# A change to a kernel

A Trainium2 kernel in raw Bass. Each change is traced through the code before it is run; then its result is given, and at the end why.

## The inputs

From the reference program:

~~~python
D_MODEL = 1024
BATCH = 1
SEQ = 256
DEPTH = 2
N_MEM = 256
EPS = 1e-6
ROPE_THETA = 10000.0
ATT_HEADS = 8
ATT_KV_HEADS = 2
ATT_HEAD_DIM = D_MODEL // ATT_HEADS
IDX_HEADS = 4
IDX_DIM = 64
TOPK_MAX = 256
Q_BLOCK = 128
GDN_HEADS = 8
GDN_DK = 128
GDN_DV = 128
CONV_K = 4
CHUNK = 64
XATT_HEADS = 4
XATT_HEAD_DIM = D_MODEL // XATT_HEADS
FF_DIM = -(-8 * D_MODEL // (3 * 256)) * 256
A_Q = ATT_HEADS * ATT_HEAD_DIM
A_KV = ATT_KV_HEADS * ATT_HEAD_DIM
I_Q = IDX_HEADS * IDX_DIM
I_K = IDX_DIM
I_W = IDX_HEADS
B_QK = GDN_HEADS * GDN_DK
B_V = GDN_HEADS * GDN_DV
B_QKV = 2 * B_QK + B_V
B_A = GDN_HEADS
B_B = GDN_HEADS
G_A = A_Q
G_B = B_V
IN_SPLITS = (A_Q, A_KV, A_KV, I_Q, I_K, I_W, B_QKV, B_A, B_B, G_A, G_B)
IN_COLS = A_Q + 2 * A_KV + I_Q + I_K + I_W + B_QKV + B_A + B_B + G_A + G_B
kernel_name = "hybrid_dsa_gdn_parallel_block"
_drawn_inputs = setup_inputs
def setup_inputs(seed: int = 0) -> dict:
    key = jax.random.key(seed)
    ks = jax.random.split(key, 24)
    f32 = jnp.float32
    def dense(k, shape, fan_in):
        return jax.random.normal(k, shape, f32) * (fan_in ** -0.5)
    def gain(k):
        return 1.0 + 0.02 * jax.random.normal(k, (DEPTH, D_MODEL), f32)
    x = jax.random.normal(ks[0], (BATCH, SEQ, D_MODEL), f32)
    mem = jax.random.normal(ks[1], (BATCH, N_MEM, D_MODEL), f32)
    offsets = jax.random.randint(ks[2], (BATCH, 1), 0, 1024, dtype=jnp.int32)
    positions = offsets + jnp.arange(SEQ, dtype=jnp.int32)[None, :]
    dt = jnp.exp(jax.random.uniform(ks[6], (DEPTH, GDN_HEADS), f32,
                                    jnp.log(0.001), jnp.log(0.1)))
    return {
        "x": x,
        "mem": mem,
        "positions": positions,
        "norm_mix_pre": gain(ks[3]),
        "w_in": dense(ks[4], (DEPTH, D_MODEL, IN_COLS), D_MODEL),
        "conv_w": 0.5 * jax.random.normal(ks[5], (DEPTH, CONV_K, B_QKV), f32),
        "a_log": jnp.log(jax.random.uniform(ks[7], (DEPTH, GDN_HEADS), f32, 1.0, 16.0)),
        "dt_bias": dt + jnp.log(-jnp.expm1(-dt)),
        "gdn_norm": 1.0 + 0.02 * jax.random.normal(ks[8], (DEPTH, GDN_DV), f32),
        "w_out": dense(ks[9], (DEPTH, A_Q, D_MODEL), A_Q),
        "norm_mix_post": gain(ks[10]),
        "norm_x_pre": gain(ks[11]),
        "norm_mem": gain(ks[12]),
        "w_xq": dense(ks[13], (DEPTH, D_MODEL, D_MODEL), D_MODEL),
        "w_xkv": dense(ks[14], (DEPTH, D_MODEL, 2 * D_MODEL), D_MODEL),
        "w_xo": dense(ks[15], (DEPTH, D_MODEL, D_MODEL), D_MODEL),
        "norm_x_post": gain(ks[16]),
        "norm_ffn_pre": gain(ks[17]),
        "w_gu": dense(ks[18], (DEPTH, D_MODEL, 2 * FF_DIM), D_MODEL),
        "w_down": dense(ks[19], (DEPTH, FF_DIM, D_MODEL), FF_DIM),
        "norm_ffn_post": gain(ks[20]),
    }
def setup_inputs(seed=0):
    import zlib
    import numpy as np
    out = dict(_drawn_inputs(seed))
    spreads = {}
    factors = {'norm_x_pre': 3.009, 'norm_x_post': 2.948, 'norm_ffn_post': 3.622}
    for name, (base, spread) in spreads.items():
        noise = np.random.default_rng([zlib.crc32(name.encode()), seed]).standard_normal(out[name].shape)
        drawn = base * np.exp(spread * noise) if base else spread * noise
        out[name] = __import__('jax').numpy.asarray(drawn.astype(out[name].dtype))
    for name, factor in factors.items():
        out[name] = (out[name] * factor).astype(out[name].dtype)
    return out
~~~

## The kernel

This version passes the check below. Parts that the changes do not touch are left out, as marked.

~~~python
from contextlib import ExitStack
import numpy as np
import concourse.bass as bass
from concourse import mybir
ALU = mybir.AluOpType
ACT = mybir.ActivationFunctionType
AX_X = mybir.AxisListType.X
F32 = mybir.dt.float32
F32R = mybir.dt.float32r
BF16 = mybir.dt.bfloat16
I32 = mybir.dt.int32
P = 128
D = 1024
KT = D // P
S = 256
TILES = S // P
DEPTH = 2
# ... lines 18 to 25 left out
X_DH = D // X_HEADS
FF = -(-8 * D // (3 * 256)) * 256
FF_BLOCKS = FF // P
NEG = -1.0e30
TAKEN = -3.0e38
SIZES = dict(q=HEADS * DH, k=KV_HEADS * DH, v=KV_HEADS * DH, iq=IDX_HEADS * IDX_DIM, ik=IDX_DIM, iw=IDX_HEADS,
             bq=D, bk=D, bv=D, ba=G_HEADS, bb=G_HEADS, ga=D, gb=D)
# ... lines 33 to 38 stand in the diff
    first, more = layer == 0, layer + 1 < DEPTH
    return (
        (both("xk", 0, 1) + [("xk", 2, 0)] if first else both("xk", 1, 2))
        + both("iq", 0) + [("small", 0, 0)] + both("k", 0) + both("v", 0) + both("q", *range(4))
        + both("bk", *range(4)) + both("bq", *range(4)) + both("bv", *range(4)) + both("ga", *range(4)) + both("gb", *range(4))
        + ([("xk", 2, 1)] if first else []) + both("xk", 3) + both("xv", 0) + [("xv", 1, 0)]
# ... lines 45 to 48 left out
        + [step for i in range(FF_SLOTS) for step in both("gate", i) + both("up", i) + (both("down", i - 1) if i else [])]
        + both("down", FF_SLOTS - 1)
    )
ORDER = [(layer,) + key for layer in range(DEPTH) for key in stream_of(layer)]
FIRST_AT = [sum(key[0] < layer for key in ORDER) for layer in range(DEPTH + 1)]
RAWS, HIGHS = 5, 4
TOTAL = len(ORDER)
HALF_AT = {key: n for n, key in enumerate(ORDER)}
BLOCK = 32
# ... lines 58 to 82 left out
        self.after = {}
        self.layer = 0
class Steps:
    def __init__(self, plan, sem, name):
        self.plan, self.sem, self.name, self.count = plan, sem, name, 0
    def mark(self, what):
        self.count += 1
        self.plan.marks[self.name, self.plan.layer, what] = self.count
        return 1
    def at(self, layer, what):
        return self.sem, self.plan.marks.get((self.name, layer, what), 1)
def program(nc, plan, x_in, mem_in, pos_in, weights, params, pre_gains, post_gains, consts, consts_b, m_dram, t_dram, out):
    with ExitStack() as ctx:
        top = [SBUF_START]
        def sb(name, cols, dt=F32, at=None, skip=0):
            start = top[0] if at is None else places[at.name] + 4 * skip
            t = nc.alloc_sbuf_tensor_at(f"sb_{name}", [P, cols], dt, offset=start, align_bytes=32)
            places[t.name] = start
            size = -(-cols * (2 if dt == BF16 else 4) // 32) * 32
            top[0] = max(top[0], start + size)
            assert top[0] <= SBUF_END, top[0]
            return t
        places = {}
        def steps(name):
            return Steps(plan, ctx.enter_context(nc.semaphore(name)), name)
        def sem(name):
            return ctx.enter_context(nc.semaphore(name))
        raw_t = sb("raw", RAWS * HALF)
        low_t = sb("low", RAWS * HALF, F32R, raw_t)
        high_t = sb("high", HIGHS * HALF, F32R)
        x_t = sb("x", TILES * D)
        mem_feat_t = sb("mem_feat", D * TILES)
        kx_t = sb("kx", D * TILES)
        vx_t = sb("vx", D * TILES)
        rope_t = sb("rope_tables", 4 * S)
# ... lines 118 to 126 stand in the diff
        th_t = sb("th", 1024)
        sq_t = sb("sq", 1024)
        decay_t = sb("decay", 2048)
        attn_t = sb("attn", 2048)
        m_t = sb("m", 2048)
        ra_t = sb("region_a", 2048)
        rb_t = sb("region_b", 2048)
        rc_t = sb("region_c", 1024)
        kd_t = sb("k_rope", KV_HEADS * S)
        v_t = sb("v", KV_HEADS * S)
        selb_t = sb("sel_bias", TILES * S, BF16, conv_t, 2 * D * TILES)
        pre_gain_t = sb("pre_gain", D, F32, gates_t, 3 * D)
        mem_high_t = sb("mem_high", D * TILES, F32R, conv_t, 2 * D * TILES)
        mem_low_t = sb("mem_low", D * TILES, F32R)
        tiny_t = sb("tiny", 480)
        after_t = sb("after", P, F32R)
        g_round_t = sb("g_round", 16, F32R)
        g_high_t, g_low_t = sb("g_high", 2048, F32R, vx_t), sb("g_low", 2048, F32R, attn_t)
        gain_t = sb("post_gain", D, F32, rc_t)
        y_high_t, y_low_t = sb("y_high", D * TILES, F32R, rb_t), sb("y_low", D * TILES, F32R, decay_t)
        ox_high_t, ox_low_t = sb("ox_high", D * TILES, F32R, attn_t), sb("ox_low", D * TILES, F32R, m_t)
        ff_t = sb("ff", 2 * 3 * 512, F32R, gates_t)
        psum = ctx.enter_context(nc.psum_tensor("psum", [P, 8, 512], F32))
        raw, high, low = (t[:, :].rearrange("p (r n) -> p r n", n=HALF) for t in (raw_t, high_t, low_t))
# ... lines 151 to 157 stand in the diff
        ff = tuple(ff_t[:, n:n + 3 * 512].rearrange("p (r k t) -> p r k t", r=3, k=2) for n in (0, 3 * 512))
        vx = vx_t[:, :].rearrange("p (c d) -> p c d", c=TILES)
        rope = rope_t[:, :].rearrange("p (w t) -> p w t", w=4)
        ident = const_t[:, C_IDENT:C_IDENT + P]
        after = const_t[:, C_AFTER:C_AFTER + P]
        upto = const_t[:, C_UPTO:C_UPTO + P]
# ... lines 164 to 171 left out
        th = th_t[:, :].rearrange("p (b n) -> p b n", b=2)
        sq = sq_t[:, :].rearrange("p (b n) -> p b n", b=2)
# ... lines 174 to 177 left out
        idx_val = ra_t[:, 1024:1536].rearrange("p (c s) -> p c s", c=TILES)
        iq = rb_t[:, 0:512].rearrange("p (b t) -> p b t", b=2)
        ik = rb_t[:, 512:768]
        small_feat = rb_t[0:TOKENWISE, 768:1024]
        rope_tmp = rc_t[:, 0:1024].rearrange("p (b n) -> p b n", b=2)
        p1 = ra_t[:, :].rearrange("p (h s) -> p h s", h=HEADS)
# ... lines 184 to 189 stand in the diff
        pt1 = rc_t[:, :].rearrange("p (h t) -> p h t", h=HEADS)
        prod = rc_t[:, :].rearrange("p (g h n) -> p g h n", g=4, h=4)
        g_upto = tuple(t[:, :].rearrange("p (c h n) -> p c h n", c=TILES, h=G_HEADS) for t in (g_high_t, g_low_t))
        g_round = g_round_t[:, :].rearrange("p (c h) -> p c h", c=TILES)
        rhs = grp(vx_t)
        m_block = vx_t[0:SOLVERS, 1024:2048].rearrange("p (j i) -> p j i", j=BLOCK)
        t_block = sq_t[0:SOLVERS, :].rearrange("p (j i) -> p j i", j=BLOCK)
        t_block_low = sq_t[SOLVERS:2 * SOLVERS, :].rearrange("p (i j) -> p i j", i=BLOCK)
        t_psum = psum[0:SOLVERS, 5:7, :].rearrange("p b (j i) -> p (b j) i", i=BLOCK)
        t_diagonal = psum[0:SOLVERS, 5:7, :].rearrange("p b n -> p (b n)")[:, 0::BLOCK + 1]
        ss_psum = psum[:, 7, 0:32].rearrange("p (c b) -> p c b", c=TILES)
        t_tmp = y_t[0:SOLVERS, 1024:1280]
        own = y_t[:, 1280:1792].rearrange("p (h n) -> p h n", h=4)
        v_new = grp(decay_t)
        k_dec = h_t[:, 0:1024].rearrange("p (h n) -> p h n", h=G_HEADS)
        state = h_t[:, 1024:2048].rearrange("p (h n) -> p h n", h=G_HEADS)
# ... lines 206 to 248 left out
        slots = steps("slots")
# ... lines 250 to 263 left out
        act_ff = steps("act_ff")
# ... lines 265 to 271 left out
        dve_ff = steps("dve_ff")
# ... lines 273 to 282 left out
        def bank(what):
            return psum[:, plan.banks.get((plan.layer, what), 0), :]
        angles = y_t[:, 2 * S:6 * S].rearrange("p (w t) -> p w t", w=4)
# ... lines 286 to 288 left out
        def mem_turned(k):
            return psum[:, 4 + k // 2, (k % 2) * S:(k % 2 + 1) * S]
        def junk(c):
            return (sq_t, th_t)[c][:, :]
        def y_tile(c):
            return psum[:, 4 + 2 * c:6 + 2 * c, :].rearrange("p b n -> p (b n)")
        def cols(ap, n):
            m = ap.shape[-1]
# ... lines 297 to 302 stand in the diff
                if n >= HIGHS:
                    act.wait_ge(slots.sem, n - HIGHS + 1)
                nc.scalar.activation(high[:, n % HIGHS, :], raw[:, n % RAWS, :], ACT.Copy).then_inc(high_ready, 1)
                done[0] = n + 1
        def lows(eng, done, upto, mine):
            for n in range(done[0], min(upto, TOTAL)):
# ... lines 309 to 313 left out
        def vector_low(n):
            layer, part, i, b = ORDER[n]
            if layer + 1 == DEPTH and part in ("gate", "up") and i == 0:
                return True
            if part == "gate" and i == 0:
                return b == 0
            if part in ("gate", "up", "down") and i not in (3, 4, 5):
# ... lines 321 to 330 left out
        def ahead(what, extra):
            return plan.after.get((plan.layer, what), 0) + extra
        block = ctx.enter_context(nc.Block())
        @block.sync
        def _(sp):
            for c in range(TILES):
                sp.dma_start(mem_block(kx_t)[:, c, :], mem_in[c * P:(c + 1) * P]).then_inc(mem_loaded[c], 16)
            for n in range(RAWS):
                sp.dma_start(raw[:, n, :], weights[n]).then_inc(raw_loaded[n], 16)
                if n == 2:
                    sp.dma_start(x, x_in.rearrange("(c p) d -> p c d", p=P)).then_inc(x_loaded, 16)
                    sp.dma_start(y_t[:, 0:S].bitcast(I32), pos_in.broadcast_to([P, S])).then_inc(pos_loaded, 16)
            sp.dma_start(const_t[:, N_FIRST:], consts[:, N_FIRST:]).then_inc(masks_loaded, 16)
            sp.dma_start(constb_t[:, :], consts_b).then_inc(masks_loaded, 16)
            for n in range(RAWS, TOTAL):
                sp.wait_ge(slots.sem, n - RAWS + 1)
                sp.dma_start(raw[:, n % RAWS, :], weights[n]).then_inc(raw_loaded[n % RAWS], 16)
            for c in range(TILES):
                for half in range(2):
                    part = slice(512 * half, 512 * half + 512)
                    sp.wait_ge(x_ready, 2 * TILES * DEPTH + 2 * c + half + 1)
# ... lines 352 to 354 left out
        def _(pe):
# ... lines 356 to 365 left out
            for layer in range(DEPTH):
# ... lines 367 to 370 left out
                def mark(done, what):
                    plan.after[layer, what] = used[0]
                    return done.mark(what)
                def claim(what, reader, banks=range(7), turns=True):
                    b = min(banks, key=lambda b: ((b - turn[0]) % 8))
                    if turns:
                        turn[0] = (b + 1) % 8
                    if b in last:
                        pe.wait_ge(*last[b][0].at(layer, last[b][1]))
                    last[b] = reader
                    plan.banks[layer, what] = b
                    return psum[:, b, :]
                def weights_here(n):
                    assert n == used[0]
                    used[0] = n + 1
                    pe.wait_ge(low_ready[n % RAWS], n // RAWS + 1)
                    return high[:, n % HIGHS, :], low[:, n % RAWS, :]
# ... lines 388 to 393 left out
                def wide_half(o, n, act, waits={}):
                    w = weights_here(n)
                    for k in range(KT):
                        if k in waits:
                            pe.wait_ge(*waits[k])
                        mm = product(o, pick(w, lambda t: t[:, k * P:(k + 1) * P]), pick(act, lambda t: t[:, k, :]), k == 0, k == KT - 1)
                    return mm
                def wide(key, act, reader, banks=range(7), waits={}):
                    o = claim(key, reader, banks)
# ... lines 403 to 408 stand in the diff
                def tall(part, i, act, outs, halves=range(2), waits={}):
                    for b in halves:
                        if b in waits:
                            pe.wait_ge(*waits[b])
                        w = weights_here(HALF_AT[layer, part, i, b])
                        for c in range(TILES):
                            for k2 in range(2):
                                k = 4 * (i % 2) + 2 * b + k2
                                mm = product(outs[c], pick(act, lambda t: t[:, k, c * P:(c + 1) * P]),
                                             pick(w, lambda t: t[:, k2 * 512:(k2 + 1) * 512]), k == 0, k == KT - 1)
                            if c == 0 and i == 3 and b == 1:
                                mm.then_inc(pe_out.sem, mark(pe_out, part))
                        mm.then_inc(slots.sem, mark(slots, (part, i) if b else ((part, i), "first")))
                def tall_end(part, i, act, outs):
                    w = []
                    for c in range(TILES):
                        for b in range(2):
                            if c == 0:
                                w.append(weights_here(HALF_AT[layer, part, i, b]))
                            for k2 in range(2):
                                k = 4 * (i % 2) + 2 * b + k2
                                mm = product(outs[c], pick(act, lambda t: t[:, k, c * P:(c + 1) * P]),
                                             pick(w[b], lambda t: t[:, k2 * 512:(k2 + 1) * 512]), k == 0, k == KT - 1)
                            if c == 1:
                                mm.then_inc(slots.sem, mark(slots, (part, i) if b else ((part, i), "first")))
                        if c == 0:
                            mm.then_inc(pe_out.sem, mark(pe_out, part))
                def two_by_tile(part, act, outs):
                    w = []
                    for c in range(TILES):
                        for i in (2, 3):
                            for b in range(2):
# ... lines 441 to 446 left out
                                if c == 1:
                                    mm.then_inc(slots.sem, mark(slots, (part, i) if b else ((part, i), "first")))
# ... lines 449 to 481 left out
                pe.wait_ge(*dve_part.at(layer, ("h_low", "mix", 1, 0)))
                wide(("iq", 0), h, (dve_rope, "iq"), (4,), waits={4: dve_part.at(layer, ("h_low", "mix", 1, 1))})
                o = claim(("small", 0), (dve_rope, "ik"), (5,))
                wide_half(o[:, 0:S], HALF_AT[layer, "small", 0, 0], h).then_inc(slots.sem, mark(slots, ("small", 0)))
# ... lines 486 to 492 left out
                for b in range(2):
# ... lines 494 to 500 left out
                    mm.then_inc(slots.sem, mark(slots, ("v", 0) if b else ("v", "first")))
# ... lines 502 to 545 left out
                def squares(j):
                    pe.wait_ge(*act_conv.at(layer, ("sq", j)))
# ... lines 548 to 639 left out
                def memory_steps(n):
                    for s in range(steps_done[0], steps_done[0] + n):
# ... lines 642 to 649 left out
                        if half == 0:
                            pe.wait_ge(mem_high_ready, KT * (2 * layer + 1) + k + 1)
# ... lines 652 to 654 left out
                        if k == KT - 1:
                            mm.then_inc(slots.sem, mark(slots, {("xk", 3, 0): (("xk", 3), "first"), ("xk", 3, 1): ("xk", 3)}.get(key, key)))
# ... lines 657 to 678 left out
                for hf in range(2):
                    pe.wait_ge(*dve_gdn.at(layer, ("t_low", 32, hf)))
                    for p in range(2):
                        what = ("t_up", 32, hf, p)
                        o = claim(what, (act_gdn, what), narrow)
                        for n in range(8):
                            g, i, first = 2 * hf + n // 4, n % 4, 2 * BLOCK * p
# ... lines 686 to 792 left out
                pe.wait_ge(*dve_part.at(layer, ("h_low", "x", 1, 0)))
# ... lines 794 to 853 left out
                if layer + 1 < DEPTH:
                    next_done, next_at = [0], [claim(("nk", 0), (act_copy, ("nk", 0)), (2,)), None]
                    def next_keys(n):
                        for s in range(next_done[0], next_done[0] + n):
# ... lines 858 to 860 left out
                            if half == 0:
                                pe.wait_ge(mem_low_ready, KT * (layer + 1) + k + 1)
                            mm = product(next_at[0][:, half * S:(half + 1) * S], pick(next_at[1], lambda t: t[:, k * P:(k + 1) * P]),
                                         pick(mem_gain, lambda t: t[:, k, :]), k == 0, k == KT - 1)
                            if k == KT - 1:
                                mm.then_inc(slots.sem, mark(slots, ("nk", 0) if half else (("nk", 0), "first")))
# ... lines 867 to 869 left out
                def down(i):
                    pe.wait_ge(*dve_part.at(layer, ("ff_low", i)))
                    for k in range(2):
# ... lines 873 to 877 left out
                        mm.then_inc(slots.sem, mark(slots, ("down", i) if k else (("down", i), "first")))
                def down_end(i):
                    pe.wait_ge(*dve_part.at(layer, ("ff_low", i)))
                    w = []
                    for c in range(TILES):
                        for half in range(2):
                            for k in range(2):
# ... lines 885 to 888 left out
                                if c == 1 and half == 1:
                                    mm.then_inc(slots.sem, mark(slots, ("down", i) if k else (("down", i), "first")))
                            if (c, half) != (1, 1):
                                mm.then_inc(pe_out.sem, mark(pe_out, ("down", c, half)))
                def first_slot():
                    gate_up = {}
                    w = {}
                    def turned(c):
# ... lines 897 to 928 left out
                    for b in range(2):
                        pe.wait_ge(*dve_part.at(layer, ("h_low", "ffn", 0, b)))
# ... lines 931 to 938 left out
                    for b in range(2):
# ... lines 940 to 942 left out
                        pe.wait_ge(*dve_part.at(layer, ("h_low", "ffn", 1, b)))
                        four("gate", 1, b, 1, 0).then_inc(slots.sem, mark(slots, ("gate", 0) if b else (("gate", 0), "first")))
                    weights_here(HALF_AT[layer, "up", 0, 1])
                    four("up", 0, 1, 0, 1)
                    for b in range(2):
                        four("up", 1, b, 0, 0)
                        four("up", 1, b, 0, 1)
                        four("up", 1, b, 1, 0).then_inc(slots.sem, mark(slots, ("up", 0) if b else (("up", 0), "first")))
                def ff_transposes():
                    what = ("ff_t", 0)
                    pe.wait_ge(*dve_ff.at(layer, ("ff", 0)))
                    o = claim(what, (dve_part, ("ff_low", 0)), range(4))
                    for k in range(2):
                        for c in range(TILES):
                            tr = pe.transpose(o[:, k * S + c * P:k * S + (c + 1) * P], ff_tok[:, c * 256 + k * P:c * 256 + (k + 1) * P], ident)
                    tr.then_inc(pe_t.sem, mark(pe_t, what))
                def first_gate():
                    o = claim(("gate", 0), (dve_ff, ("silu", 0)), range(4))
                    n = HALF_AT[layer, "gate", 0, 0]
# ... lines 962 to 967 left out
                    weights_here(n)
                    for k in range(KT):
                        pe.matmul(o[:, 0:S], w[1][:, k * P:(k + 1) * P], h[0][:, k, :], start=False, stop=False)
                    for half in range(2):
                        pe.wait_ge(*dve_part.at(layer, ("h_low", "ffn", 1, half)))
                        for k in range(4 * half, 4 * half + 4):
                            mm = pe.matmul(o[:, 0:S], w[0][:, k * P:(k + 1) * P], h[1][:, k, :], start=False, stop=(k == KT - 1))
                    mm.then_inc(slots.sem, mark(slots, (("gate", 0), "first")))
                    wide_half(o[:, S:2 * S], HALF_AT[layer, "gate", 0, 1], h).then_inc(slots.sem, mark(slots, ("gate", 0)))
                by_tile = layer + 1 == DEPTH
                for i in range(FF_SLOTS):
                    if i == 0 and by_tile:
# ... lines 980 to 990 stand in the diff
                    else:
                        down(i - 1)
                down_end(FF_SLOTS - 1)
        @block.scalar
        def _(act):
            act.dma_start(const_t[:, 0:N_FIRST], consts[:, 0:N_FIRST]).then_inc(consts_loaded, 16)
            act.dma_start(param_t[:, :], params[0]).then_inc(param_loaded, 16)
            for c in range(TILES):
                act.wait_ge(mem_loaded[c], 16)
                nc.scalar.activation(xn[:, c, :], mem_block(kx_t)[:, c, :], ACT.Square, scale=D ** -0.5, accum_out=ss[:, c:c + 1]).then_inc(mem_act, 1)
            act.dma_start(pre_gain_t[:, :], pre_gains[0:1, :].broadcast_to([P, D])).then_inc(pre_loaded, 16)
            def mem_highs(half):
                for k in range(4 * half, 4 * half + 4):
                    nc.scalar.activation(mem_gain[0][:, k, :], mem_feat[:, k, :], ACT.Copy, scale=param_t[:, R_MEM + k:R_MEM + k + 1])\
# ... lines 1005 to 1008 left out
            for j in range(4):
                act.wait_ge(mem_pe, j + 1)
                for k in (2 * j, 2 * j + 1):
                    nc.scalar.activation(mem_gain[0][:, k, :], mem_turned(k), ACT.Copy, scale=param_t[:, R_MEM + k:R_MEM + k + 1])\
# ... lines 1013 to 1016 left out
            for layer in range(DEPTH):
                plan.layer = layer
                high_parts = lambda upto: highs(act, done, upto + HIGHS - 3)
                def square_x(which, c, half):
                    part = slice(512 * half, 512 * half + 512)
                    nc.scalar.activation(xn[:, c, part], x[:, c, part], ACT.Square, scale=D ** -0.5, accum_out=(ss_a, ss)[half][:, c:c + 1])\
# ... lines 1023 to 1029 left out
                def h_highs(which):
                    for c in range(TILES):
                        for half in range(2):
# ... lines 1033 to 1035 left out
                            nc.scalar.activation(h[0][:, 4 * half:4 * half + 4, c * P:(c + 1) * P],
                                                 bank(what).rearrange("p (k t) -> p k t", k=4), ACT.Copy).then_inc(act_part.sem, act_part.mark(what))
                def h_high(which, c, half):
                    what = ("h", which, c, half)
                    act.wait_ge(*pe_t.at(layer, what))
                    nc.scalar.activation(h[0][:, 4 * half:4 * half + 4, c * P:(c + 1) * P],
                                         bank(what).rearrange("p (k t) -> p k t", k=4), ACT.Copy).then_inc(act_part.sem, act_part.mark(what))
# ... lines 1043 to 1046 left out
                def norms_by_tile():
# ... lines 1048 to 1055 left out
                    act.wait_ge(*slots.at(layer, ("xo", 3)))
# ... lines 1057 to 1071 left out
                def half_squares(part, product):
                    high_parts(ahead((product, 1), 3))
                    act.wait_ge(*slots.at(layer, (product, 1)))
# ... lines 1075 to 1077 left out
                def post_and_pre_norm(part, product, row, which):
# ... lines 1079 to 1081 left out
                    for c in range(TILES):
# ... lines 1083 to 1093 left out
                        else:
                            act.wait_ge(*slots.at(layer, (product, LAST[product])))
# ... lines 1096 to 1113 left out
                def copy(out, src, producer, what, done, name, extra=3, **kw):
                    high_parts(ahead(what, extra))
                    act.wait_ge(*producer.at(layer, what))
                    nc.scalar.activation(out, src, ACT.Copy, **kw).then_inc(done.sem, done.mark(name))
# ... lines 1118 to 1121 left out
                if layer == 0:
                    highs(act, done, HIGHS)
                    for j in range(4):
                        act.wait_ge(mem_low_ready, 2 * j + 2)
                        nc.scalar.activation(flat(mem_feat[:, 2 * j:2 * j + 2, :]), psum[:, 4 + j, :], ACT.Copy).then_inc(mem_act, 1)
# ... lines 1127 to 1142 left out
                if layer == 0:
# ... lines 1144 to 1146 left out
                    nc.scalar.activation(after_t[:, :], after, ACT.Copy).then_inc(after_ready, 1)
# ... lines 1148 to 1151 left out
                nc.scalar.activation(beta, small[:, :, 12:20], ACT.Tanh, scale=0.5).then_inc(act_gdn.sem, act_gdn.mark("beta"))
                nc.scalar.activation(a_exp, param_t[:, R_ALOG:R_ALOG + 8], ACT.Exp).then_inc(act_gdn.sem, act_gdn.mark("a"))
                act.wait_ge(*dve_gate.at(layer, "abs"))
                nc.scalar.activation(ga_e, ga_abs, ACT.Exp, scale=-1.0).then_inc(act_gdn.sem, act_gdn.mark("e"))
# ... lines 1156 to 1176 left out
                nc.scalar.activation(e_last, psum[:, 7, 32:40], ACT.Exp).then_inc(act_gdn.sem, act_gdn.mark("e_last"))
                nc.scalar.activation(e_cum, psum[:, 7, 40:48], ACT.Exp).then_inc(act_gdn.sem, act_gdn.mark("e_cum"))
                def conv_last_tap(j):
                    key = CONV_SLOTS[j]
                    high_parts(ahead(key, 2 if j == 10 else 3))
                    act.wait_ge(*slots.at(layer, key))
                    for b in range(2):
                        nc.scalar.activation(conv[:, 2 * j + b, :], bank(key)[:, b * S:(b + 1) * S], ACT.Copy,
                                             scale=tap(3, 2 * j + b)).then_inc(act_conv.sem, act_conv.mark(("conv", j, b)))
                def conv_tanh(j):
# ... lines 1187 to 1189 left out
                    nc.scalar.activation(th[:, j % 2, :], flat(conv[:, 2 * j:2 * j + 2, :]), ACT.Tanh, scale=0.5)\
                        .then_inc(act_conv.sem, act_conv.mark(("tanh", j)))
                def conv_square(j):
# ... lines 1193 to 1195 left out
                    nc.scalar.activation(sq[:, j % 2, :], flat(conv[:, 2 * j:2 * j + 2, :]), ACT.Square)\
                        .then_inc(act_conv.sem, act_conv.mark(("sq", j)))
# ... lines 1198 to 1249 left out
                def gate(part, i, block0):
                    high_parts(ahead((part, i), 3))
                    act.wait_ge(*slots.at(layer, (part, i)))
# ... lines 1253 to 1256 left out
                for i in range(4):
                    gate("gb", i, 8)
                    if i == 0:
                        act.wait_ge(*dve_gdn.at(layer, "t_block"))
                        nc.scalar.activation(t_block_low, t_psum.rearrange("p j i -> p i j"), ACT.Copy).then_inc(act_gdn.sem, act_gdn.mark("t_block_low"))
# ... lines 1262 to 1264 left out
                        nc.scalar.activation(t_block, t_psum, ACT.Copy).then_inc(act_gdn.sem, act_gdn.mark("t_block"))
# ... lines 1266 to 1279 left out
                for hf in range(2):
                    for p in range(2):
                        what, first = ("t_up", 32, hf, p), 2 * BLOCK * p
# ... lines 1283 to 1289 left out
                if layer + 1 < DEPTH:
                    act.wait_ge(mem_high_ready, KT * (2 * layer + 2))
# ... lines 1292 to 1295 left out
                for g in range(4):
# ... lines 1297 to 1303 left out
                    nc.scalar.activation(th[:, g % 2, :], bank(("o", g)), ACT.Square).then_inc(act_gdn.sem, act_gdn.mark(("o_sq", g)))
# ... lines 1305 to 1344 left out
                if layer + 1 < DEPTH:
# ... lines 1346 to 1350 left out
                if layer + 1 < DEPTH:
                    post_and_pre_norm("x", "xo", 2, "ffn")
                else:
                    norms_by_tile()
                act.wait_ge(*dve_part.at(layer, ("h_low", "ffn", 1, 1)))
                if layer + 1 < DEPTH:
                    load_pre_gain(3)
# ... lines 1358 to 1367 stand in the diff
                    turned = i == 0 and layer + 1 == DEPTH
                    if turned:
# ... lines 1370 to 1376 stand in the diff
            act.wait_ge(pre_loaded, 16 * 3 * DEPTH)
            act.wait_ge(gain_loaded, 16 * 3 * DEPTH)
        @block.gpsimd
        def _(pool):
            pool.wait_ge(consts_loaded, 16)
            for c in range(TILES):
                pool.wait_ge(mem_act, c + 1)
                nc.gpsimd.tensor_tensor(rs[:, c:c + 1], ss[:, c:c + 1], eps_col, ALU.add).then_inc(mem_pool, 1)
# ... lines 1385 to 1390 left out
            for layer in range(DEPTH):
                plan.layer = layer
                def rsqrt(sums, r, ready, what, name, more=eps_col):
                    pool.wait_ge(*ready.at(layer, what))
                    nc.gpsimd.tensor_tensor(r, sums, more, ALU.add).then_inc(pool_norm.sem, pool_norm.mark(("mean", name)))
                    pool.wait_ge(*pool_norm.at(layer, ("mean", name)))
                    nc.gpsimd.tensor_tensor(r, r, neghalf[:, 0:1], ALU.pow).then_inc(pool_norm.sem, pool_norm.mark(name))
                def prenorm(which, more=None, tiles=range(TILES)):
                    for c in tiles:
# ... lines 1400 to 1402 left out
                        nc.gpsimd.tensor_tensor(more_x[:, c:c + 1], ss_a[:, c:c + 1], eps_col, ALU.add).then_inc(pool_norm.sem, pool_norm.mark(("half_x", which, c)))
# ... lines 1404 to 1460 left out
        def _(dve):
# ... lines 1462 to 1468 left out
            def mem_lows(half, before, turned=None):
                for k in range(4 * half, 4 * half + 4):
                    dve.wait_ge(mem_high_ready, before + (k + 1 if turned is None else k + 2 - k % 2))
# ... lines 1472 to 1510 left out
            for layer in range(DEPTH):
                plan.layer = layer
                def link(ins, done, name):
                    ins.then_inc(done.sem, done.mark(name))
                    dve.wait_ge(*done.at(layer, name))
# ... lines 1516 to 1521 left out
                def h_low(which, c):
                    for half in range(2):
# ... lines 1524 to 1526 left out
                        V.tensor_tensor(h[1][:, to[0], to[1]], bank(what).rearrange("p (k t) -> p k t", k=4),
                                        h[0][:, to[0], to[1]].bitcast(F32), ALU.subtract).then_inc(dve_part.sem, dve_part.mark(("h_low", which, c, half)))
# ... lines 1529 to 1533 left out
                def prenorm(which, row, between=None):
# ... lines 1535 to 1545 left out
                    for c in range(TILES):
                        for half in range(2):
# ... lines 1548 to 1551 left out
                            V.tensor_tensor(h[1][:, to[0], to[1]], bank(what).rearrange("p (k t) -> p k t", k=4),
                                            h[0][:, to[0], to[1]].bitcast(F32), ALU.subtract).then_inc(dve_part.sem, dve_part.mark(("h_low", which, c, half)))
# ... lines 1554 to 1588 left out
                def rotate(what, key, out, blocks, cos, half, name, buf):
# ... lines 1590 to 1592 left out
                    dve.wait_ge(*slots.at(layer, key))
# ... lines 1594 to 1601 left out
                def rotate_ik():
# ... lines 1603 to 1612 left out
                    V.tensor_tensor(ik[64:P], src, tmp, ALU.add).then_inc(dve_rope.sem, dve_rope.mark("ik_upper"))
# ... lines 1614 to 1697 left out
                def conv_silu(j):
                    c2 = flat(conv[:, 2 * j:2 * j + 2, :])
                    dve.wait_ge(*act_conv.at(layer, ("tanh", j)))
# ... lines 1701 to 1776 left out
                for g in range(4):
# ... lines 1778 to 1784 left out
                    for part in range(2):
                        low_parts(ahead(("kq", g), 2 + part))
                        first = 1 + 4 * (2 * g + part)
                        eliminate(range(first, min(first + 4, BLOCK - 1)))
                for j in range(HEADS // 2):
# ... lines 1790 to 1793 left out
                    V.scalar_tensor_tensor(out=flat(y[:, 2 * j:2 * j + 2, :]), in0=flat(gates[:, 2 * j:2 * j + 2, :]), scalar=1.0,
                                           in1=bank(("att", j)), op0=ALU.add, op1=ALU.mult).then_inc(dve_att.sem, dve_att.mark(("att", j)))
# ... lines 1796 to 1830 left out
                def o_mean(g):
# ... lines 1832 to 1835 left out
                    V.scalar_tensor_tensor(out=oscale[:, c, s4], in0=oss[:, c, s4], scalar=1.0 / DH, in1=o_eps[:, c, s4],
                                           op0=ALU.mult, op1=ALU.add).then_inc(dve_gdn.sem, dve_gdn.mark(("o_mean", g)))
# ... lines 1838 to 1903 left out
                if layer + 1 < DEPTH:
                    for half in range(2):
                        mem_lows(half, KT * (2 * layer + 2))
                if layer + 1 < DEPTH:
                    postnorm("x", "xo", 1)
                    prenorm("ffn", 2)
                else:
                    postnorm("x", "xo", 1, between=norms_by_tile)
                    h_low("ffn", 0)
                    low_parts(ahead("xo", 3))
                    norm_tile("ffn", 1)
                    low_parts(ahead("xo", 4))
# ... lines 1916 to 1934 stand in the diff
                low_parts(FIRST_AT[layer + 1] + 3)
CONV_SLOTS = [(part, i) for part in ("bk", "bq", "bv") for i in range(4)]
LAST = {"out": 3, "xo": 3, "down": FF_SLOTS - 1}
def mem_block(t):
    return t[:, :].rearrange("p (c d) -> p c d", c=TILES)
def flat(ap):
# ... lines 1941 to 1959 left out
def lay_out(inputs):
# ... lines 1961 to 1964 left out
    for layer in range(DEPTH):
        w_in = w["w_in"][layer]
        part = lambda name: w_in[:, COL[name]:COL[name] + SIZES[name]]
# ... lines 1968 to 1972 left out
        for n, (at, name, i, b) in enumerate(ORDER):
# ... lines 1974 to 1993 left out
    for layer in range(DEPTH):
# ... lines 1995 to 2003 left out
    for layer in range(DEPTH):
# ... lines 2005 to 2009 left out
def kernel(**inputs):
# ... lines 2011 to 2016 left out
    plan = Plan()
# ... lines 2018 to 2026 left out
~~~

## The check

Each version is built for the chip and then run in the instruction-level simulator with its race detector on. The run must end, and the outputs must be finite and agree with the reference within bounds. A version can fail by a data race, a semaphore race, a deadlock, NaN or inf, wrong values, a read of memory that it has not written, or a refusal by the build. The simulator fills memory that was never written with NaN and refuses most reads of bytes that still belong to an earlier tile. The race detector takes semaphore waits and drains, with what follows from them, as order. Queue order serves between TensorE's matmuls and transposes, except in the row-tile case below; on another engine it does not order a compute instruction's write after an earlier compute instruction's read, whatever the distance. It also counts as data races, when nothing orders them, two engines on one PSUM bank and 32-partition quadrant, reads included; two matmuls from different row tiles of one tiling mode into one bank and quadrant; and two Pool instructions in which different Q7 cores both read or both write the same 16 partitions, the cores being counted from each operand's start partition. A wait on an engine's compute instruction covers its earlier compute instructions. Most reads of SBUF or PSUM bytes last written under another tensor's name are refused, padding included.

## Change 1, to the kernel above

~~~diff
--- before.py
+++ after.py
@@ -33,6 +33,7 @@
 COL = dict(zip(SIZES, np.cumsum([0] + list(SIZES.values())[:-1]).tolist()))
 HALF = KT * P
 FF_SLOTS = FF // 256
+FF_PAIR = {"gate": 2, "up": 0}
 TOKENWISE = IDX_HEADS + 2 * G_HEADS
 both = lambda part, *which: [(part, i, b) for i in which for b in range(2)]
 def stream_of(layer):
@@ -118,9 +119,8 @@
         const_t = sb("const", N_CONST)
         constb_t = sb("const_b", 5 * P, BF16)
         param_t = sb("param", N_PARAM)
-        h_high_t = sb("h_high", D * TILES, F32R)
-        h_low_t = sb("h_low", D * TILES, F32R)
-        h_t = sb("h_place", D * TILES, F32, h_high_t)
+        h_both_t = sb("h_both", 2 * D * TILES, F32R)
+        h_t = sb("h_place", D * TILES, F32, h_both_t)
         y_t = sb("y", D * TILES)
         gates_t = sb("gates", 2 * D * TILES)
         conv_t = sb("conv", 3 * D * TILES)
@@ -151,7 +151,8 @@
         x = x_t[:, :].rearrange("p (c d) -> p c d", c=TILES)
         feat = lambda t: t[:, 0:D * TILES].rearrange("p (k t) -> p k t", t=S)
         mem_feat, kx, y = feat(mem_feat_t), feat(kx_t), feat(y_t)
-        h = feat(h_high_t), feat(h_low_t)
+        h = feat(h_both_t), feat(h_both_t[:, D * TILES:])
+        h_both = h_both_t[:, :].rearrange("p (s k t) -> p k s t", s=2, t=S)
         mem_gain = feat(mem_high_t), feat(mem_low_t)
         y_parts = feat(y_high_t), feat(y_low_t)
         ox = feat(ox_high_t), feat(ox_low_t)
@@ -184,6 +185,7 @@
         t_up = grp(ra_t)
         q = gates_t[:, 0:2048].rearrange("p (h t) -> p h t", h=HEADS)
         ff_tok = ra_t[:, 0:512]
+        gate_sum, up_sum = y_t[:, 0:512], y_t[:, 512:1024]
         pt0 = rb_t[:, :].rearrange("p (h t) -> p h t", h=HEADS)
         t_low = grp(rb_t)
         p0 = y_t[:, 0:1024].rearrange("p (h s) -> p h s", h=HEADS)
@@ -297,6 +299,11 @@
             return ap.unsqueeze(2).broadcast_to([P, m, n])
         def heads(ap, m):
             return ap.unsqueeze(1).broadcast_to([P, m, ap.shape[-1]])
+        def ff_pair(part):
+            b = FF_PAIR[part]
+            return psum[:, b:b + 2, :].rearrange("p b (s t) -> p b t s", s=2)
+        def in_pairs(i):
+            return i > (1 if plan.layer + 1 == DEPTH else 0)
         def highs(act, done, upto):
             for n in range(done[0], min(upto, TOTAL)):
                 act.wait_ge(raw_loaded[n % RAWS], 16 * (n // RAWS + 1))
@@ -403,6 +410,14 @@
                     for b in range(2):
                         mm = wide_half(o[:, b * S:(b + 1) * S], HALF_AT[(layer,) + key + (b,)], act, {} if b else waits)
                         mm.then_inc(slots.sem, mark(slots, key if b else (key, "first")))
+                def wide_pair(part, i):
+                    for b in range(2):
+                        o = claim((part, i, b), (dve_ff, ("sum", part, i)), (FF_PAIR[part] + b,), False)
+                        w = weights_here(HALF_AT[layer, part, i, b])
+                        for k in range(KT):
+                            pe.matmul(o, w[0][:, k * P:(k + 1) * P], h_both[:, k, :, :], start=(k == 0), stop=False)
+                            mm = pe.matmul(o[:, 0:S], w[1][:, k * P:(k + 1) * P], h[0][:, k, :], start=False, stop=(k == KT - 1))
+                        mm.then_inc(slots.sem, mark(slots, (part, i) if b else ((part, i), "first")))
                 def keys_half(i, b, at):
                     o = claim(("xk", i, b), (act_copy, ("xk", i, b)), (at,))
                     wide_half(o[:, 0:S], HALF_AT[layer, "xk", i, b], mem_gain).then_inc(slots.sem, mark(slots, ("xk", i, b)))
@@ -980,11 +995,14 @@
                         first_slot()
                     elif i == 0:
                         first_gate()
+                    elif in_pairs(i):
+                        wide_pair("gate", i)
+                        wide_pair("up", i)
                     else:
                         wide(("gate", i), h, (dve_ff, ("silu", i)), (2,) if i == 1 and by_tile else range(4))
                     if i == 1 and by_tile:
                         ff_transposes()
-                    if i > 0 or not by_tile:
+                    if not in_pairs(i) and (i > 0 or not by_tile):
                         wide(("up", i), h, (dve_part, ("ff_low", i)), range(4))
                     if i == 0:
                         down_banks = y_banks("down")
@@ -1358,10 +1376,10 @@
                     copy(flat(kx[:, 0:2, :]), bank(("nk", 0)), slots, ("nk", 0), act_copy, ("nk", 0))
                 for i in range(FF_SLOTS):
                     high_parts(ahead(("gate", i), 1 if i == 0 and layer + 1 == DEPTH else 3))
-                    act.wait_ge(*slots.at(layer, ("gate", i)))
+                    act.wait_ge(*(dve_ff.at(layer, ("sum", "gate", i)) if in_pairs(i) else slots.at(layer, ("gate", i))))
                     if i >= 2:
                         act.wait_ge(*dve_ff.at(layer, ("silu", i - 2)))
-                    nc.scalar.activation(th[:, i % 2, :], bank(("gate", i)), ACT.Tanh, scale=0.5).then_inc(act_ff.sem, act_ff.mark(("tanh", i)))
+                    nc.scalar.activation(th[:, i % 2, :], gate_sum if in_pairs(i) else bank(("gate", i)), ACT.Tanh, scale=0.5).then_inc(act_ff.sem, act_ff.mark(("tanh", i)))
                     high_parts(ahead(("up", i), 3))
                     if i >= 3:
                         act.wait_ge(*slots.at(layer, ("down", i - 3)))
@@ -1370,7 +1388,7 @@
                         act.wait_ge(*pe_t.at(layer, ("ff_t", 0)))
                     else:
                         act.wait_ge(*dve_ff.at(layer, ("ff", i)))
-                    nc.scalar.activation(ff[0][:, i % 3, :, :].rearrange("p k t -> p (k t)"), bank(("ff_t", 0) if turned else ("up", i)), ACT.Copy)\
+                    nc.scalar.activation(ff[0][:, i % 3, :, :].rearrange("p k t -> p (k t)"), up_sum if in_pairs(i) else bank(("ff_t", 0) if turned else ("up", i)), ACT.Copy)\
                         .then_inc(act_part.sem, act_part.mark(("ff", i)))
                 post_and_pre_norm("ffn", "down", None, None)
             act.wait_ge(param_loaded, 16 * DEPTH)
@@ -1916,19 +1934,27 @@
                     h_low("ffn", 1)
                 for i in range(FF_SLOTS):
                     turned = i == 0 and layer + 1 == DEPTH
+                    paired = in_pairs(i)
                     low_parts(ahead(("gate", i), 0 if turned else 3))
+                    if paired:
+                        dve.wait_ge(*slots.at(layer, ("gate", i)))
+                        V.tensor_reduce(gate_sum.rearrange("p (b t) -> p b t", b=2), ff_pair("gate"), AX_X, ALU.add)\
+                            .then_inc(dve_ff.sem, dve_ff.mark(("sum", "gate", i)))
                     dve.wait_ge(*act_ff.at(layer, ("tanh", i)))
-                    link(V.scalar_tensor_tensor(out=sq[:, i % 2, :], in0=th[:, i % 2, :], scalar=1.0, in1=bank(("gate", i)),
+                    link(V.scalar_tensor_tensor(out=sq[:, i % 2, :], in0=th[:, i % 2, :], scalar=1.0, in1=gate_sum if paired else bank(("gate", i)),
                                                 op0=ALU.add, op1=ALU.mult), dve_ff, ("silu", i))
                     low_parts(ahead(("up", i), 2))
                     dve.wait_ge(*slots.at(layer, ("up", i)))
-                    V.scalar_tensor_tensor(out=ff_tok if turned else bank(("up", i)), in0=sq[:, i % 2, :], scalar=0.5, in1=bank(("up", i)),
+                    if paired:
+                        link(V.tensor_reduce(up_sum.rearrange("p (b t) -> p b t", b=2), ff_pair("up"), AX_X, ALU.add), dve_ff, ("sum", "up", i))
+                    up = up_sum if paired else bank(("up", i))
+                    V.scalar_tensor_tensor(out=ff_tok if turned else up, in0=sq[:, i % 2, :], scalar=0.5, in1=up,
                                            op0=ALU.mult, op1=ALU.mult).then_inc(dve_ff.sem, dve_ff.mark(("ff", i)))
                     if turned:
                         low_parts(ahead(("up", 0), 4))
                     low_parts(ahead(("up", i), 3))
                     dve.wait_ge(*act_part.at(layer, ("ff", i)))
-                    V.tensor_tensor(ff[1][:, i % 3, :, :].rearrange("p k t -> p (k t)"), bank(("ff_t", 0) if turned else ("up", i)),
+                    V.tensor_tensor(ff[1][:, i % 3, :, :].rearrange("p k t -> p (k t)"), up if not turned else bank(("ff_t", 0)),
                                     ff[0][:, i % 3, :, :].rearrange("p k t -> p (k t)").bitcast(F32), ALU.subtract)\
                         .then_inc(dve_part.sem, dve_part.mark(("ff_low", i)))
                 postnorm("ffn", "down", 2, final=True)
~~~

### Trace

1. Hunks in order.
 - `FF_PAIR` gives gate base bank 2 and up base bank 0.
 - `h_high_t` and `h_low_t` become one `h_both_t` of 4096 F32R columns; `h_t` ("h_place", 2048 F32 columns) is re-anchored on it.
 - `h` becomes two feature views of it; `h_both` is a `p k s t` view.
 - `gate_sum` and `up_sum` name `y_t` columns 0:512 and 512:1024.
 - `ff_pair` and `in_pairs` are helpers: a reduction view over two banks, and the choice of slots.
 - `wide_pair` is a new PE routine: two banks per part, claimed singly, with the same `slots` increments.
 - The PE FFN loop selects it.
 - ACT's tanh waits for `("sum","gate",i)` and reads `gate_sum`; its ff copy reads `up_sum`.
 - DVE adds two `tensor_reduce` instructions, and `silu`, `ff` and `ff_low` use the sums.

2. Layout of `h_both`. The old pair took 2 × 2048 × 4 = 16384 bytes, and the new tensor takes 4096 × 4 = 16384, so later addresses stay put. `h[0]` is columns 0:2048 and `h[1]` is 2048:4096. `"p (s k t) -> p k s t"` with s=2, t=256 gives k=8; element (k,s,t) is at 2048s+256k+t, which is `h[s][:,k,t]`. The view is right.

3. Names of the bytes. `k_dec` and `state` are written under "h_place" in the first 2048 columns. Are they still under that name when PE reads `h_both` in the FFN? ACT writes `h[0][...]` and DVE writes `h[1][...]` for "ffn" first, both under `h_both`, covering every k and both tiles. Other uses of the old tensor names, if any, stand in left-out lines.

4. `wide_pair` arithmetic. `o` is a full bank, 512 fp32. For k=0, `pe.matmul(o, w[0]..., h_both[:, 0, :, :], start=True)` streams 2 × 256 = 512 columns, the moving limit, and writes all 512. Columns 0:256 get high×high and 256:512 get high×low. The second matmul adds low×high into `o[:, 0:S]` with start=False, where the bits are set. At k=4 both add, and k=7 ends the bank. Only columns 0:256 see a stop; `last_mm`, by the Trainium skill's PSUM page, behaves as 0x0, so this leaves no data effect. The sum of the halves is the usual three-term product. The rhs is [P,2,256] against a [P,512] output: equal element counts, K on partitions, no later dim stepping a whole row of the tensor (2048 against 4096).

5. Are all of `h`'s halves ready? Layer 0 pairs begin at i=1, after `first_gate`, which waits `("h_low", "ffn", 1, half)` for both halves; that covers earlier DVE work and the ACT highs DVE read. Layer 1 pairs begin at i=2, after `first_slot` has waited `("h_low","ffn",1,b)`.

6. PSUM claims. For layer 0 i=1, `claim(("gate",1,0), ..., (2,), False)` then bank 3. Each waits the bank's last reader: "nk", `("ox_low", 3)`, `("silu",0)` or `("ff_low",0)`. `silu` follows ACT's tanh read through a DVE wait, and `ff_low` follows ACT's ff copy. For i=2, banks 2 and 3 wait `("sum","gate",1)`, the sole read of the pair; banks 0 and 1 wait `("sum","up",1)`. At layer 1 i=2, bank 2 waits `("silu",1)`, and banks 0, 1 and 3 wait whichever ff_t, up or first-slot reader was last. The last i (10, FF being 2816) repeats this. While DVE reduces banks 2 and 3, PE writes 0, 1 or the down banks. Ordered.

7. The dropped bank keys: `plan.banks` has no `("gate",i)` for paired i, so `bank` would return 0. Each paired use is behind `if paired` or `if in_pairs(i)`; `up if not turned else bank(("ff_t", 0))` gives `up_sum`. The `("up",0)` bank is still read when `turned`, as before. No stale default is reached in the printed lines.

8. The DVE reduce. `ff_pair` yields [P,2,256,2] from PSUM with the innermost step 256; axis X folds s into [P,2,256], and the output view `"p (b t) -> p b t", b=2` has that shape. One PSUM input, fp32 SBUF output, three free dims: legal. The advanced-details page allows one instruction to read several PSUM banks. Column order is b·256+t, which is what the old `o[:, b*S:...]` gave. The parameter order of `tensor_reduce` is not settled by a printed earlier call.

9. `gate_sum` hazards. DVE writes it at i, ACT waits `("sum","gate",i)`, reads, and increments tanh; DVE waits tanh before `silu`, which also orders the reduce before that DVE read. For the i+1 overwrite, ACT's read was waited for and DVE's own `silu` read is closed by `link`.

10. `up_sum` hazards. The reduce is linked, then the in-place multiply increments `("ff",i)`; ACT waits it and copies; DVE waits `("ff",i)` on `act_part` and subtracts. Can the reduce of i+1 overwrite while `ff_low` of i still reads? No semaphore names that read directly. Between them stands the link on `("silu", i+1)`, a later DVE instruction, and a wait on it covers earlier ones. The write is ordered.

11. Are the `y_t` columns dead? `y`, `p0`, `t_tmp` and `own` belong to the mixer; the FFN follows the h-low waits of the cross-attention block. Whether the hidden `xn` lies there is not printed; even then its ffn use feeds `h`, complete before the first pair, and the final squares follow `down_end`, which waits the last `ff_low`. The operands `sq`, `th` and `y_t` all start at partition 0, so the two-input VectorE quadrant hang does not arise.

12. Deadlock check on the new ACT wait. With a = halves used after gate i, ACT's `high_parts` reaches index a+3, needing slots ≥ a, met when gate i finishes. DVE's lows reach a+2, needing the highs just made. Then DVE waits gate i and reduces, ACT goes on, and DVE waits tanh. PE's gate i claim needs the sum of i-1, issued one DVE iteration earlier; up i needs the up sum of i-1, likewise. ACT's `("silu", i - 2)` and `("down", i - 3)` are older. No cycle shows. For up i, with a = halves used after up i instead, DVE's lows run to a+2 before the up wait and need highs through a+1, that is slots a-2, which is before up i begins.

13. Counts. `slots` still gets one increment per half with the same keys, so `ahead`, `FIRST_AT` and `LAST` hold. `dve_ff` gains increments, all from DVE in emission order, and `mark` renumbers them. `turns=False` leaves `turn` unmoved, and claims still wait their readers.

14. Weighing. No fault was found in the printed lines. The riskiest new access is the rewrite of `up_sum` one slot later, closed by `link(... ("silu", i))`. What remains is builder acceptance of the [P,2,256] moving operand against a flat output, and of the reduce call. The forecast is that the version passes.

Verdict before the run: it passes the check (chance of passing: 87 in 100).

### Result

The version passed the check. It also gave the right result on a Trainium2 chip.

## Why change 1 passed

A near version read memory that it had not written, or went out of bounds:

~~~text
RuntimeError: Attempt to read data for sbuf tensor sb_h_both_60 (id: 17) accessed memory that's potentially conflicting with
  - sb_h_high_61 (line 100, 
~~~

From that version to this one:

~~~diff
--- before.py
+++ after.py
@@ -121,7 +121,5 @@
         param_t = sb("param", N_PARAM)
         h_both_t = sb("h_both", 2 * D * TILES, F32R)
-        h_high_t = sb("h_high", D * TILES, F32R, h_both_t)
-        h_low_t = sb("h_low", D * TILES, F32R, h_both_t, D * TILES)
-        h_t = sb("h_place", D * TILES, F32, h_high_t)
+        h_t = sb("h_place", D * TILES, F32, h_both_t)
         y_t = sb("y", D * TILES)
         gates_t = sb("gates", 2 * D * TILES)
@@ -154,5 +152,5 @@
         feat = lambda t: t[:, 0:D * TILES].rearrange("p (k t) -> p k t", t=S)
         mem_feat, kx, y = feat(mem_feat_t), feat(kx_t), feat(y_t)
-        h = feat(h_high_t), feat(h_low_t)
+        h = feat(h_both_t), feat(h_both_t[:, D * TILES:])
         h_both = h_both_t[:, :].rearrange("p (s k t) -> p k s t", s=2, t=S)
         mem_gain = feat(mem_high_t), feat(mem_low_t)
~~~

The place that could most easily have broken is the name under which the bytes of `h_both_t` are last written. `wide_pair` streams `h_both[:, k, :, :]`, high and low halves in one operand, so the read goes by the name "h_both".

ACT writes `h[0]` and DVE writes `h[1]`. With `h = feat(h_both_t), feat(h_both_t[:, D * TILES:])` both writes go under that same name, before the waits on `("h_low", "ffn", 1, half)` or `("h_low", "ffn", 1, b)` that precede the first pair. `k_dec` and `state` do write the first 2048 columns as "h_place", but the ffn writes of `h[0]` cover all those columns again.

In the near version `h` was `feat(h_high_t), feat(h_low_t)`, two further tensors placed over `h_both_t`. The addresses were the same; the read of `sb_h_both` met bytes belonging to `sb_h_high`, as the message says. The reading instruction is likely the first matmul of `wide_pair`. The deciding rule is the check's: most reads of SBUF or PSUM bytes last written under another tensor's name are refused.

The new sums hold too: `link` on `("silu", i + 1)` orders the next write of `up_sum` after the earlier `ff_low` read, and the next claims of a pair's two banks in the same layer wait for its `("sum", part, i)`.

The trace in hindsight. The forecast was right. Step 3 decided it: it asked under which name the bytes are written and found both halves rewritten under `h_both`. Step 14 nevertheless ranked `up_sum` as riskiest, where the near run shows the naming to be the tested risk.

False: step 10, "No semaphore names that read directly". The subtraction increments `dve_part.mark(("ff_low", i))`; what is absent is a DVE wait on it, and the silu link closes the order.

Steps 3 and 11 left other old-name uses and the place of `xn` to left-out lines. The pass settles the reduce call and the [P,2,256] operand for the build, and the chip run gave the right result.

To carry over. When two tensors are merged so that one operand can span both, check that every part of that operand is last written under the merged tensor's name, since this check refuses most reads under an aliased name even at identical addresses.
